# A change to a kernel

A Trainium2 kernel in raw Bass. Each change is traced through the code before it is run; then its result is given, and at the end why.

## The inputs

From the reference program:

~~~python
D_MODEL = 1024
BATCH = 1
SEQ = 128
DEPTH = 1
DEC_BATCH = 1
DEC_SEQ = 512
PAST_LEN = 128
GRID_W = 64
N_HEADS = 8
QK_NOPE = 64
QK_ROPE = 32
V_HEAD = 64
Q_LORA = 256
KV_LORA = 128
ROPE_AXIS = QK_ROPE // 2
ROPE_BASE = 10000.0
ATTN_SCALE = (QK_NOPE + QK_ROPE) ** -0.5
Q_BLOCK = 128
D_CONV = D_MODEL
CONV_W = 3
N_GROUPS = 4
EXP_PER_GROUP = 8
N_EXPERTS = N_GROUPS * EXP_PER_GROUP
TOP_K = 2
D_EXPERT = 256
EPS = 1e-6
IN_COLS = 3 * D_CONV + Q_LORA + KV_LORA + QK_ROPE + 2 * D_MODEL
kernel_name = "hybrid_dit_conv_mla_hmoe_step"
_drawn_inputs = setup_inputs
def setup_inputs(seed: int = 0) -> dict:
    key = jax.random.key(seed)
    ks = jax.random.split(key, 32)
    f32 = jnp.float32
    def nrm(k, shape, scale):
        return jax.random.normal(k, shape, f32) * scale
    def gain(k, shape):
        return 1.0 + 0.05 * jax.random.normal(k, shape, f32)
    L = DEPTH
    return {
        'x_prompt': nrm(ks[0], (BATCH, SEQ, D_MODEL), 1.0),
        'x_sample': nrm(ks[1], (DEC_BATCH, DEC_SEQ, D_MODEL), 1.0),
        'cache_ckv': nrm(ks[2], (DEC_BATCH, DEPTH, PAST_LEN, KV_LORA), 1.0),
        'cache_krope': nrm(ks[3], (DEC_BATCH, DEPTH, PAST_LEN, QK_ROPE), 1.0),
        'c': nrm(ks[4], (DEC_BATCH, D_MODEL), 1.0),
        'c_ctx': nrm(ks[5], (D_MODEL,), 1.0),
        'norm1': gain(ks[6], (L, D_MODEL)),
        'w_ada': nrm(ks[7], (L, D_MODEL, 6 * D_MODEL), D_MODEL ** -0.5),
        'b_ada': nrm(ks[8], (L, 6 * D_MODEL), 0.02),
        'w_in': nrm(ks[9], (L, D_MODEL, IN_COLS), D_MODEL ** -0.5),
        'conv_w': nrm(ks[10], (L, CONV_W, D_CONV), CONV_W ** -0.5),
        'w_conv_out': nrm(ks[11], (L, D_CONV, D_MODEL), D_CONV ** -0.5),
        'q_norm': gain(ks[12], (L, Q_LORA)),
        'w_uq': nrm(ks[13], (L, Q_LORA, N_HEADS * (QK_NOPE + QK_ROPE)), Q_LORA ** -0.5),
        'kv_norm': gain(ks[14], (L, KV_LORA)),
        'w_ukv': nrm(ks[15], (L, KV_LORA, N_HEADS * (QK_NOPE + V_HEAD)), KV_LORA ** -0.5),
        'w_o': nrm(ks[16], (L, N_HEADS * V_HEAD, D_MODEL), (N_HEADS * V_HEAD) ** -0.5),
        'w_mix_out': nrm(ks[17], (L, D_MODEL, D_MODEL), D_MODEL ** -0.5),
        'norm2': gain(ks[18], (L, D_MODEL)),
        'w_grp': nrm(ks[19], (L, D_MODEL, N_GROUPS), D_MODEL ** -0.5),
        'w_exp': nrm(ks[20], (L, D_MODEL, N_EXPERTS), D_MODEL ** -0.5),
        'w_up': nrm(ks[21], (L, N_EXPERTS, D_MODEL, D_EXPERT), D_MODEL ** -0.5),
        'w_gate': nrm(ks[22], (L, N_EXPERTS, D_MODEL, D_EXPERT), D_MODEL ** -0.5),
        'w_down': nrm(ks[23], (L, N_EXPERTS, D_EXPERT, D_MODEL), D_EXPERT ** -0.5),
        'final_norm': gain(ks[24], (D_MODEL,)),
    }
def setup_inputs(seed=0):
    import zlib
    import numpy as np
    out = dict(_drawn_inputs(seed))
    spreads = {}
    factors = {'cache_ckv': 3.464, 'cache_krope': 5.759, 'q_norm': 8.0}
    for name, (base, spread) in spreads.items():
        noise = np.random.default_rng([zlib.crc32(name.encode()), seed]).standard_normal(out[name].shape)
        drawn = base * np.exp(spread * noise) if base else spread * noise
        out[name] = __import__('jax').numpy.asarray(drawn.astype(out[name].dtype))
    for name, factor in factors.items():
        out[name] = (out[name] * factor).astype(out[name].dtype)
    return out
~~~

## The kernel

This version passes the check below. Parts that the changes do not touch are left out, as marked.

~~~python
from contextlib import ExitStack
import numpy as np
import concourse.bass as bass
from concourse import mybir
ALU = mybir.AluOpType
ACT = mybir.ActivationFunctionType
AXX = mybir.AxisListType.X
F32 = mybir.dt.float32
F32R = mybir.dt.float32r
BF16 = mybir.dt.bfloat16
U32 = mybir.dt.uint32
I32 = mybir.dt.int32
P = 128
D = 1024
KD = D // P
N_SAMPLE, N_PROMPT, N_PAST = 512, 128, 128
T = N_SAMPLE + N_PROMPT
NT = T // P
NTS = N_SAMPLE // P
HALF = T // 2
NH, NOPE, ROPE, VH = 8, 64, 32, 64
QK = NOPE + ROPE
QL, KVL = 256, 128
LAT = QL + KVL + ROPE
KEYS = N_SAMPLE + N_PAST
NKT = KEYS // P
ALLK = KEYS + N_PROMPT
SCALE = float(QK) ** -0.5
# ... lines 29 to 33 left out
PIECE = 2048
# ... lines 35 to 39 left out
X_MAX = 2 * ((2 * T // P - 1 + 1) // 2)
# ... lines 41 to 48 left out
K_MULT = K_VAL + 4 * NT
K_EVEN = K_MULT + NT - 1
K_N = K_EVEN + X_MAX // 2
def constants():
# ... lines 53 to 59 left out
    tok = np.arange(N_SAMPLE)
    ang = np.stack([(tok // GRID_W).astype(np.float32)[:, None] * inv,
                    (tok % GRID_W).astype(np.float32)[:, None] * inv], 1).astype(np.float32)
    for k, f in ((K_COS, np.cos), (K_SIN, np.sin)):
        c[:, k:k + 64] = f(ang).reshape(NTS, P, 16).transpose(1, 0, 2).reshape(P, 64)
# ... lines 65 to 73 left out
def build(nc, io):
    es = ExitStack()
    def sem(name):
        return es.enter_context(nc.semaphore(name))
    placed = []
    def sb(name, shape, dt=F32, scope=None):
        placed.append(int(np.prod(shape[1:])) * (2 if dt == BF16 else 4))
        return (scope or es).enter_context(nc.sbuf_tensor(name, shape, dt))
    H2D = nc.dram_tensor("h2_rows", [T, D], F32, kind="Internal").ap()
    YD = nc.dram_tensor("expert_rows", [2 * T, D], F32, kind="Internal").ap()
# ... lines 84 to 90 left out
    stat = sb("stat", [P, 96])
# ... lines 92 to 104 left out
    raw = [sb(f"raw{i}", [P, PIECE], scope=mixer) for i in range(4)]
    hi = [sb(f"hi{i}", [P, PIECE], F32R, scope=mixer) for i in range(2)]
    lo = [sb(f"lo{i}", [P, PIECE], F32R, scope=mixer) for i in range(2)]
    hT = [sb(f"hT{i}", [P, KD, T], F32R, scope=mixer) for i in range(2)]
    RINGS = 8 * PIECE * 4 + 2 * KD * T * 4
    part0 = ExitStack()
    x_tok = sb("x_tok", [P, NT, D], scope=part0)
    xnT = sb("xnT", [P, KD, T], scope=part0)
    sq0 = sb("sq0", [P, D], scope=part0)
    mod1 = sb("mod1", [5, 2 * D], scope=part0)
    cond2 = sb("cond2", [P, KD, 2], scope=part0)
    vecs = sb("vecs", [48, P], scope=part0)
    part0.close()
    part1 = ExitStack()
    lat = sb("lat", [P, NT + 1, LAT], scope=part1)
    cqT = [sb(f"cqT{i}", [P, 2, T], F32R, scope=part1) for i in range(2)]
    ckvT = [sb(f"ckvT{i}", [P, ALLK], F32R, scope=part1) for i in range(2)]
    qtok = [sb(f"qtok{i}", [P, NH, QK], scope=part1) for i in range(2)]
    rt = [sb(f"rt{i}", [P, NH, 2, 8], scope=part1) for i in range(4)]
    part1.close()
    oT = [sb(f"oT{i}", [P, 4, T], F32R, scope=mixer) for i in range(2)]
# ... lines 126 to 131 stand in the diff
    qn_b = sb("qn_b", [P, QL], scope=part2)
    kvn_b = sb("kvn_b", [P, KVL], scope=part2)
    part2.close()
    part3 = ExitStack()
    cT = [sb(f"cT{i}", [P, KD, T], F32R, scope=part3) for i in range(2)]
    part3c = ExitStack()
    cg_s = [sb(f"cg_s{i}", [P, T], scope=part3c) for i in range(2)]
    u = [sb(f"u{i}", [P, T + 4], scope=part3c) for i in range(2)]
    cv = [sb(f"cv{i}", [P, T + 2], scope=part3c) for i in range(2)]
    stg_c = sb("stg_c", [4, 4 * 256], scope=part3c)
    part3c.close()
    merged = sb("merged", [P, KD, T], scope=part3)
    sg = [sb(f"sg{i}", [P, T], scope=part3) for i in range(2)]
    part3.close()
# ... lines 146 to 163 left out
    lg36 = sb("lg36", [NG + NE, T])
# ... lines 165 to 176 left out
    wh = [sb(f"wh{i}", [P, PIECE], F32R) for i in range(3)]
    wl = [sb(f"wl{i}", [P, PIECE], F32R) for i in range(3)]
    gate2 = sb("gate2", [P, 2, D])
    assert sum(placed) >= RINGS
    x1 = sb("x1", [P, NT, D])
    gate1 = sb("gate1", [P, 2, D])
    sq2 = sb("sq2", [P, D])
    p7 = ExitStack()
    wr = [[sb(f"wraw{k}{i}", [P, PIECE], scope=p7) for i in range(2)] for k in range(2)]
    early = ExitStack()
    h2T = sb("h2T", [P, KD, T], scope=early)
    early.close()
    wr += [[sb(f"wraw2{i}", [P, PIECE], scope=p7) for i in range(2)]]
    p7.close()
    p8 = ExitStack()
    ya = [sb(f"ya{i}", [P, 2, D], scope=p8) for i in range(2)]
# ... lines 193 to 199 stand in the diff
        "mod_parts_in", "mod_sum", "mod_rows_w", "gate1_in", "shift2_in", "gate2_in"))
    x_in = [sem(f"x_in{i}") for i in range(NT)]
    x_again = [sem(f"x_again{i}") for i in range(NT)]
    raw_in = [sem(f"raw_in{i}") for i in range(4)]
    hi_done, lo_done, piece_used = sem("hi_done"), sem("lo_done"), sem("piece_used")
    dchain, achain = sem("dve_chain"), sem("act_chain")
    s_ukv_v = sem("w_ukv_v_in")
    s_vT, c_vT, s_cond2, s_cond = sem("vT_ps"), sem("vT_sb"), sem("cond2"), sem("cond4_rdy")
    stg_ready = sem("stg_ready")
    mod_w = [sem(f"mod_w{i}") for i in range(2)]
    s_rms0, s_xn, s_xT, s_xTe = sem("rms0"), sem("xn"), sem("xT_ps"), sem("xT_sb")
    s_m1T, s_aff, s_hhi, s_hlo = sem("mod1T_ps"), sem("h_affine"), sem("h_hi"), sem("h_lo")
    s_lat, s_rmsl, s_latn, s_lT, s_lTh, s_lTe = (sem(n) for n in (
        "lat_ps", "rms_lat", "lat_norm", "latT_ps", "latT_hi", "latT_sb"))
    s_q, s_qr, s_tq, s_tqe, s_kv, s_kve = (sem(n) for n in (
        "q_ps", "q_roped", "qT_ps", "qT_sb", "kv_ps", "kv_sb"))
    s_sc, s_mx, s_ex, s_pn, s_tp, s_pe, s_pv, s_oh, s_ol = (sem(n) for n in (
        "scores", "neg_max", "exps", "probs", "pT_ps", "pT_sb", "pv", "o_hi", "o_lo"))
# ... lines 218 to 226 left out
    s_gx, s_dx, s_mask, s_pos = sem("grp_exp"), sem("top2_exp"), sem("mask_rdy"), sem("pos_ps")
    s_tri, s_hots, s_lists, s_rdy = sem("tri_rdy"), sem("hots_rdy"), sem("lists_ps"), sem("lists_rdy")
    s_extra, s_gx_in, s_dx_in = (sem(n) for n in ("extra_rdy", "grp_shift", "top2_diff"))
    s_atg, s_ats = sem("at_g_rdy"), sem("at_s_rdy")
    s_latw = sem("lat_w")
    turns = {nc.sync: sem("sp_turns"), nc.gpsimd: sem("pool_turns"), nc.scalar: sem("act_turns")}
    w_done = [[sem(f"moe_{what}_{k}") for k in "abc"] for what in ("hi", "lo", "used")]
    wr_in = [[sem(f"moe_raw_{k}{i}") for i in range(2)] for k in "abc"]
    s_tr, s_xgh, s_xgl, s_si, s_act, s_at, s_aT, s_aTh, s_ya, s_yd, s_xg0 = (sem(n) for n in (
        "xgT_ps", "xgT_hi", "xgT_lo", "silu_up", "act_rdy", "actT_ps", "actT_sb", "actT_hi", "y_lower", "y_upper", "xg_zeroed"))
    gat, sct = ([sem(f"{n}{i}") for i in range(2)] for n in ("gathered", "scattered"))
    ya_in = [sem(f"ya_in{i}") for i in range(2)]
    y_out = [sem(f"y_out{i}") for i in range(2)]
# ... lines 240 to 247 stand in the diff
    kcol = [0, 128, 256, 384, 640, 512]
    stream = [0, 0, 0, 0, 1]
    spans = [(0, N_SAMPLE, 0), (N_SAMPLE, T, 1)]
    POOL_LO = 5
    N_ADA1 = 8
    N_LAT, N_ADA2, N_UQ, N_UKV, N_ATT, N_CONV, N_G, N_M, N_MIX = 8, 10, 14, 15, 16, 24, 40, 48, 56
    units = [(h, i) for h in range(NH) for i in range(NT)]
    def nth(j0, d):
        return j0 + (d + 1)
    def nth_dma(j0, d, each=16):
        return j0 * (each // 2) + (each // 2 * (d - d % 2) + each)
    A, B, C = range(3)
    def wait_alone(eng, sem_, value):
# ... lines 261 to 265 left out
    def sp_moe(sp):
# ... lines 267 to 272 left out
        def mod_row(st, part):
            return MODS[st:st + 1, part * D:(part + 1) * D].partition_broadcast(P)
        def load_up(kind, j0, d):
# ... lines 276 to 278 left out
            t = v3(wr[kind][d % 2], 4, 2 * DE)
            rows = slice(kind * 512, (kind + 1) * 512)
            sp.dma_start(t[:, :, 0:DE], expert(io["w_up"], e, rows)).then_inc(wr_in[kind][d % 2], 16)
            sp.dma_start(t[:, :, DE:], expert(io["w_gate"], e, rows)).then_inc(wr_in[kind][d % 2], 16)
        def load_down(j0, d):
# ... lines 284 to 286 left out
            sp.dma_start(v3(wr[C][d % 2], 2, D), expert(io["w_down"], e, slice(0, DE))).then_inc(wr_in[C][d % 2], 16)
# ... lines 288 to 292 left out
        for st in range(2):
            sp.dma_start(gain2[:, st, :], mod_row(st, 2)).then_inc(s_n2, 16)
        for st in range(2):
            sp.dma_start(shift2[:, st, :], mod_row(st, 1)).then_inc(s_sh2, 16)
# ... lines 297 to 304 left out
        for st in range(2):
            sp.dma_start(gate2[:, st, :], mod_row(st, 3)).then_inc(s_g2, 16)
        X = extra_of(sp)
# ... lines 308 to 331 left out
    def store(sp, i):
        sp.wait_ge(s_yt, i + 1)
        dst = io["y_sample"][0, i * P:(i + 1) * P, :] if i < NTS else io["y_prompt"][0]
        sp.dma_start(dst, yt[i % 2][:, :]).then_inc(y_out[i % 2], 16)
    def pool_moe(pool):
# ... lines 337 to 343 left out
        def gather(j0, d):
            p = d % 2
            index(at_g, 0, s_atg, j0, d)
            pool.indirect_dma_start(
                out=xg[p][:, :], out_offset=None, in_=H2D,
                in_offset=bass.IndirectOffsetOnAxis(ap=at_g[p][:, :], axis=0),
                bounds_check=T - 1, oob_is_err=False).then_inc(gat[p], 16)
# ... lines 351 to 353 left out
        def scatter(j0, d):
# ... lines 355 to 358 left out
            pool.indirect_dma_start(
                out=YD, out_offset=bass.IndirectOffsetOnAxis(ap=at_s[p][:, :], axis=0),
                in_=yo[p][:, :], in_offset=None, bounds_check=2 * T - 1,
# ... lines 362 to 382 left out
        X = extra_of(pool)
# ... lines 384 to 402 left out
    def pe_logits(pe, i):
        pe.wait_ge(s_wr, 32)
        pe.wait_ge(s_h2Te, i + 1)
        o = bank[6 + i // NTS][0:NG + NE, (i % NTS) * P:(i % NTS + 1) * P]
        for k in range(KD):
            x = pe.matmul(o, wrt[:, k, :], h2T[:, k, i * P:(i + 1) * P], start=(k == 0), stop=(k == KD - 1))
        if i >= NTS - 1:
            x.then_inc(s_lg, 1)
    def pe_moe(pe):
        def prod(out, st, mv, first, last):
            pe.matmul(out, st[0], mv[0], start=first, stop=False)
            pe.matmul(out, st[0], mv[1], start=False, stop=False)
            return pe.matmul(out, st[1], mv[0], start=False, stop=last)
# ... lines 416 to 421 left out
        for i in range(NT):
            pe.wait_ge(s_lge, 1 if i < NTS else 2)
# ... lines 424 to 449 left out
        def up(kind, j0, d):
# ... lines 451 to 456 left out
            wv = [v3(t[kind], 4, 2 * DE) for t in (wh, wl)]
# ... lines 458 to 468 left out
        def down(j0, d):
# ... lines 470 to 474 left out
            wv = [v3(t[C], 2, D) for t in (wh, wl)]
# ... lines 476 to 491 left out
        X = extra_of(pe)
# ... lines 493 to 498 left out
    def act_moe(act, link):
        for i in range(NT):
            act.wait_ge(s_mixe, NT + i + 1)
            link(act.activation(sq2[:, :], x1[:, i, :], ACT.Square, accum_out=stat[:, R2 + i:R2 + i + 1]))
            act.activation(stat[:, R2 + 8 + i:R2 + 9 + i], stat[:, R2 + i:R2 + i + 1], ACT.Sqrt,
                           scale=1.0 / D, bias=stat[:, 95:96]).then_inc(s_rms2, 1)
# ... lines 505 to 509 left out
        act.copy(wh[A][:, :], wr[A][0][:, :]).then_inc(w_done[0][A], 1)
        for c in range(2):
            act.wait_ge(s_lg, c + 1)
            cs = slice(0, N_SAMPLE) if c == 0 else slice(N_SAMPLE, T)
            act.copy(lg36[:, cs], bank[6 + c][0:NG + NE, 0:N_SAMPLE if c == 0 else N_PROMPT]).then_inc(s_lge, 1)
        act.wait_ge(s_gx_in, 1)
        act.activation(r_ge[:, :, :], r_gs[:, :, :], ACT.Exp).then_inc(s_gx, 1)
        act.wait_ge(wr_in[B][0], 32)
        act.copy(wh[B][:, :], wr[B][0][:, :]).then_inc(w_done[0][B], 1)
        act.wait_ge(s_dx_in, 1)
        act.activation(r5[4][:, :], r5[3][:, :], ACT.Exp).then_inc(s_dx, 1)
        act.wait_ge(wr_in[C][0], 16)
        act.copy(wh[C][:, :], wr[C][0][:, :]).then_inc(w_done[0][C], 1)
        def hi_of(kind, j0, d):
# ... lines 524 to 526 left out
            act.copy(wh[kind][:, :], wr[kind][d % 2][:, :]).then_inc(w_done[0][kind], 1)
# ... lines 528 to 532 left out
        def xg_hi(j0, d):
            act.wait_ge(s_tr, nth(j0, d))
            for b in range(2):
                x = act.copy(xgT[d % 2][0][:, 4 * b:4 * b + 4, :], v3(bank[b], 4, P))
            x.then_inc(s_xgh, 1)
        def y_half(j0, d):
# ... lines 539 to 541 left out
            act.activation(yo[d % 2][:, 0:512], bank[5][:, :], ACT.Copy,
                           scale=weights[:, bass.ds(j0 + d, 1)]).then_inc(s_ya, 1)
# ... lines 544 to 556 left out
        X = extra_of(act)
# ... lines 558 to 564 left out
        for i in range(NT):
# ... lines 566 to 568 left out
            link(act.activation(yt[i % 2][:, :], x1[:, i, :], ACT.Square, accum_out=stat[:, R3 + i:R3 + i + 1]))
            act.activation(stat[:, R3 + 8 + i:R3 + 9 + i], stat[:, R3 + i:R3 + i + 1], ACT.Sqrt,
                           scale=1.0 / D, bias=stat[:, 95:96]).then_inc(s_rms3, 1)
    def h2T_out(act, i):
        act.wait_ge(s_h2T, i + 1)
        for b in range(2):
            x = act.copy(h2T[:, 4 * b:4 * b + 4, i * P:(i + 1) * P], v3(bank[2 + 2 * (i % 2) + b], 4, P))
        x.then_inc(s_h2Te, 1)
    def dve_moe(dve, link):
# ... lines 578 to 587 left out
        link(dve.tensor_copy(lg[:, :, :], v3(bank[0], NT, NG + NE)))
        def wide(ap, n):
            return ap.unsqueeze(2).to_broadcast([P, NT, n])
        def pick(src, top, hot_, n):
            rev = cst[:, K_REV + NE - n:K_REV + NE].unsqueeze(1).to_broadcast([P, NT, n])
            t = r_t[:, 0, :, 0:n]
            link(dve.tensor_reduce(top, src, AXX, ALU.max))
            link(dve.tensor_tensor(hot_, src, wide(top, n), ALU.is_equal))
            link(dve.tensor_mul(t, hot_, rev))
            link(dve.tensor_reduce(r5[7][:, :], t, AXX, ALU.max))
# ... lines 598 to 601 left out
        link(dve.tensor_scalar(r_gh[:, :, :], r_gh[:, :, :], BIG, -BIG, ALU.mult, ALU.add))
# ... lines 603 to 605 left out
        link(dve.scalar_tensor_tensor(out=el, in0=hot[:, 0], scalar=-4 * BIG, in1=el, op0=ALU.mult, op1=ALU.add))
# ... lines 607 to 609 left out
        def picked(dst, table):
            link(dve.tensor_mul(r_t[:, :, :, :], hot[:, :, :, :], table))
            link(dve.tensor_reduce(dst, r_t[:, :, :, :], AXX, ALU.add))
# ... lines 613 to 618 left out
        link(dve.tensor_reduce(r5[5][:, :], r_ge[:, :, :], AXX, ALU.add))
# ... lines 620 to 622 left out
        link(dve.reciprocal(val[:, 0, :, 2], r5[6][:, :]))
# ... lines 624 to 626 left out
        mult = cst[:, K_MULT:K_MULT + NT - 1]
        link(dve.tensor_tensor(r_k[:, :, :], cnt.unsqueeze(2).to_broadcast([P, NE, NT - 1]),
                               mult.unsqueeze(1).to_broadcast([P, NE, NT - 1]), ALU.is_gt))
        link(dve.tensor_reduce(r_x[0][:, :], r_k[:, :, :], AXX, ALU.add))
# ... lines 631 to 637 left out
        link(dve.scalar_tensor_tensor(out=skip[:, :], in0=skip[:, :], scalar=float(NE - 1), in1=iota,
                                      op0=ALU.add, op1=ALU.subtract))
# ... lines 640 to 643 left out
        link(dve.tensor_tensor(k, flat.unsqueeze(2).to_broadcast([P, 2 * NT, NT - 1]),
                               mult.unsqueeze(1).to_broadcast([P, 2 * NT, NT - 1]), ALU.is_ge))
        link(dve.tensor_reduce(beyond.rearrange("p c t -> p (c t)"), k, AXX, ALU.add))
        picked(move, over(skip[:, :]))
        dve.scalar_tensor_tensor(out=slot, in0=beyond, scalar=-float(P), in1=place, op0=ALU.mult, op1=ALU.add)
        link(dve.scalar_tensor_tensor(out=tile, in0=place, scalar=float(P), in1=move, op0=ALU.is_ge, op1=ALU.mult))
# ... lines 650 to 665 left out
        dve.tensor_scalar(lists[:, :, :], v3(bank[7], 2, TILES), float(FAR), None, ALU.add)
        dve.tensor_copy(weights[:, :], bank[7][:, 2 * TILES:3 * TILES]).then_inc(s_rdy, 1)
        dve.tensor_scalar(r5[7][:, 0:X_MAX // 2], cst[:, K_EVEN:K_EVEN + X_MAX // 2], incl[:, NE - 1:NE], 2.0,
                          ALU.is_lt, ALU.mult)
# ... lines 670 to 672 left out
        dve.tensor_reduce(r5[6][:, 0:1], r5[7][:, 0:X_MAX // 2], AXX, ALU.add)
        link(dve.tensor_reduce(r_e[:, :], by_q, AXX, ALU.add))
# ... lines 675 to 683 left out
        def xg_lo(j0, d):
            dve.wait_ge(s_xgh, nth(j0, d))
            for b in range(2):
                x = dve.tensor_sub(xgT[d % 2][1][:, 4 * b:4 * b + 4, :], v3(bank[b], 4, P),
                                   xgT[d % 2][0][:, 4 * b:4 * b + 4, :].bitcast(F32))
            x.then_inc(s_xgl, 1)
        def act_out(j0, d):
# ... lines 691 to 693 left out
            dve.tensor_copy(actT[0][:, :, :], v3(bank[4], 2, P)).then_inc(s_aTh, 1)
            dve.wait_ge(s_aTh, nth(j0, d))
            dve.tensor_sub(actT[1][:, :, :], v3(bank[4], 2, P), actT[0][:, :, :].bitcast(F32)).then_inc(s_aT, 1)
        def y_half(j0, d):
# ... lines 698 to 700 left out
            dve.tensor_scalar(yo[d % 2][:, 512:D], bank[6][:, :], weights[:, bass.ds(j0 + d, 1)], None,
                              ALU.mult).then_inc(s_yd, 1)
# ... lines 703 to 716 left out
        X = extra_of(dve)
# ... lines 718 to 726 left out
        for i in range(NT + 1):
# ... lines 728 to 733 left out
            if i >= 1:
                n = i - 1
                dve.wait_ge(s_rms3, n + 1)
                link(dve.reciprocal(stat[:, 72 + n:73 + n], stat[:, R3 + 8 + n:R3 + 9 + n]))
                dve.scalar_tensor_tensor(out=yt[n % 2][:, :], in0=x1[:, n, :], scalar=stat[:, 72 + n:73 + n],
                                         in1=fn_b[:, :], op0=ALU.mult, op1=ALU.mult).then_inc(s_yt, 1)
    block = es.enter_context(nc.Block())
    @block.sync
    def _(sp):
# ... lines 743 to 747 left out
        def x_rows(i):
            return io["x_sample"][0, i * P:(i + 1) * P, :] if i < NTS else io["x_prompt"][0]
        for i in range(NT):
            sp.dma_start(x_tok[:, i, :], x_rows(i)).then_inc(x_in[i], 16)
        def load(n, src, k, c, i=0, step=0):
            if n >= 4:
                wait_alone(sp, lo_done, i * step + (n - 3))
            sp.dma_start(v3(raw[n % 4], k, c), src).then_inc(raw_in[n % 4], 16)
# ... lines 756 to 770 left out
        load(N_UQ, kpc(io["w_uq"][0]), 2, NH * QK)
        sp.wait_ge(lo_done, N_UKV - 3)
        for e, s_in in enumerate((raw_in[N_UKV % 4], s_ukv_v)):
            sp.dma_start(v3(raw[N_UKV % 4][:, e * 512:], NH, 64),
                         io["w_ukv"][0].rearrange("p (h s c) -> s p h c", s=2, h=NH)[e]).then_inc(s_in, 16)
        for h in range(NH):
            ada(N_ATT + h, 12 + h)
        with sp.Fori(0, 4) as it:
            for q, c0 in enumerate((C_CG, C_U, C_BG)):
# ... lines 780 to 797 left out
        for st in range(2):
            sp.dma_start(gate1[:, st, :], MODS[st:st + 1, 0:D].partition_broadcast(P)).then_inc(s_g1, 16)
# ... lines 800 to 803 left out
    def _(pool):
        def mod_store(c):
            pool.wait_ge(stg_ready, c + 1)
# ... lines 807 to 820 left out
        pool.wait_ge(stg_ready, 24)
# ... lines 822 to 837 left out
    def _(pe):
        def prod(out, st, mv, first, last):
            pe.matmul(out, st[0], mv[0], start=first, stop=False)
            pe.matmul(out, st[0], mv[1], start=False, stop=False)
            return pe.matmul(out, st[1], mv[0], start=False, stop=last)
        def prod2(outs, st, mvs, first, last):
            for o, m in zip(outs, mvs):
                pe.matmul(o, st[0], m[0], start=first, stop=False)
            for o, m in zip(outs, mvs):
                pe.matmul(o, st[0], m[1], start=False, stop=False)
            for o, m in zip(outs, mvs):
                x = pe.matmul(o, st[1], m[0], start=False, stop=last)
            return x
        def ada(n, out, i=0, step=0):
            pe.wait_ge(lo_done, i * step + (n + 1))
            wh_, wl_ = v3(hi[n % 2], KD, 256), v3(lo[n % 2], KD, 256)
# ... lines 854 to 874 left out
        for c in range(N_ADA1):
            if c >= 2:
                pe.wait_ge(stg_ready, c - 1)
            ada(c, bank[6 + c % 2][:, 0:256])
        pe.wait_ge(s_mod1, 32)
        pe.wait_ge(stg_ready, N_ADA1)
# ... lines 881 to 885 left out
        for kh in range(2):
            n = N_LAT + kh
            pe.wait_ge(lo_done, n + 1)
            wv = [v3(t, 4, LAT) for t in (hi[n % 2], lo[n % 2])]
# ... lines 890 to 900 left out
        for c in range(4):
            pe.wait_ge(stg_ready, N_ADA1 + c - 1)
            ada(N_ADA2 + c, bank[6 + c % 2][:, 0:256])
        pe.wait_ge(stg_ready, N_ADA1 + 4)
# ... lines 905 to 916 left out
        wq = [v3(t, 2, NH * QK) for t in (hi[N_UQ % 2], lo[N_UQ % 2])]
# ... lines 918 to 925 left out
        def q_turn(i):
# ... lines 927 to 929 left out
            for h in range(NH):
# ... lines 931 to 942 left out
        for hp in range(NH // 2):
# ... lines 944 to 949 left out
        for kt in range(NKT + 1):
            pe.wait_ge(s_kve, j - 3)
            prod(bank[j % 4][:, :], [t[:, kt * P:(kt + 1) * P] for t in ckvT],
                 [t[:, NH * NOPE:NH * P] for t in wkv], True, True).then_inc(s_kv if kt < NKT else piece_used, 1)
            j += 1
        def scores(n):
            h, i = units[n]
            if n >= 2:
                pe.wait_ge(s_ex, n - 1)
            qh = qT[:, h, i * P:(i + 1) * P]
            if i < NTS:
                for c in range(2):
                    x = pe.matmul(bank[2 * (n % 2) + c][:, 0:HALF], qh, kT[:, h, c * HALF:(c + 1) * HALF],
                                  start=True, stop=True)
            else:
                x = pe.matmul(bank[2 * (n % 2)][:, 0:P], qh, kT[:, h, KEYS:ALLK], start=True, stop=True)
            x.then_inc(s_sc, 1)
        def p_turn(n):
            h, i = units[n]
            pe.wait_ge(s_pn, n + 1)
            if n >= 1:
                pe.wait_ge(s_pe, n)
            for kt in range(NKT if i < NTS else 1):
                x = pe.transpose(bank[4 + kt // 4][:, (kt % 4) * P:(kt % 4 + 1) * P],
                                 prob[n % 2][:, kt * P:(kt + 1) * P], ident)
            x.then_inc(s_tp, 1)
# ... lines 976 to 989 stand in the diff
        scores(0)
        scores(1)
# ... lines 992 to 1007 stand in the diff
            for p in range(3):
                n = N_CONV + p
                pe.wait_ge(lo_done, it * 4 + (n + 1))
                wv = [v3(t, KD, 256) for t in (hi[n % 2], lo[n % 2])]
                for mm in range(2):
                    pe.wait_ge(blk_free, it * 6 + max(q - 3, 0) + 1)
                    if q == 2:
                        pe.wait_ge(stg_ready, it + 20)
                    for k in range(KD):
                        x = prod2(halves(q % 4), [t[:, k, mm * P:(mm + 1) * P] for t in wv],
                                  [[t[:, k, c * HALF:(c + 1) * HALF] for t in hT] for c in range(2)],
                                  k == 0, k == KD - 1)
                    x.then_inc(piece_used if mm else blk_done, 1)
                    q += 1
            pe.wait_ge(stg_ready, it + 20)
# ... lines 1023 to 1025 left out
        pe.wait_ge(stg_ready, 24)
        for n0, kd, mv, g in ((N_G, KD, cT, 0), (N_M, 4, oT, 1)):
            with pe.Fori(0, 2) as it:
                for mp in range(2):
                    for kind, (free, done, kk, rhs) in enumerate(((gate_free, gate_done, KD, hT),
# ... lines 1031 to 1033 left out
                        wv = [v3(t, kk, 256) for t in (hi[n % 2], lo[n % 2])]
                        for mm in range(2):
# ... lines 1036 to 1039 left out
                            for k in range(kk):
                                x = prod2(halves(2 * kind + mm), [t[:, k, mm * P:(mm + 1) * P] for t in wv],
                                          [[t[:, k, c * HALF:(c + 1) * HALF] for t in rhs] for c in range(2)],
# ... lines 1043 to 1046 left out
        for c in range(2):
            for kh in range(2):
                n = N_MIX + 2 * c + kh
                pe.wait_ge(lo_done, n + 1)
                wv = [v3(t, 4, 512) for t in (hi[n % 2], lo[n % 2])]
# ... lines 1052 to 1072 left out
    def _(act):
        links = [0]
        def link(x):
            links[0] += 1
            x.then_inc(achain, 1)
            act.wait_ge(achain, links[0])
        def split_hi(n, size, i=0, step=0):
            act.wait_ge(raw_in[n % 4], i * (4 * step) + 16 * (n // 4 + 1))
            if n >= 2:
                act.wait_ge(piece_used, i * step + (n - 1))
            act.copy(hi[n % 2][:, 0:size], raw[n % 4][:, 0:size]).then_inc(hi_done, 1)
# ... lines 1084 to 1086 left out
        for i in range(NT):
            act.wait_ge(x_in[i], 16)
            link(act.activation(sq0[:, :], x_tok[:, i, :], ACT.Square, accum_out=stat[:, i:i + 1]))
        act.wait_ge(s_tri, 3)
        act.activation(stat[:, 0:NT], stat[:, 0:NT], ACT.Sqrt, scale=1.0 / D, bias=stat[:, 95:96]).then_inc(s_rms0, 1)
        split_hi(0, PIECE)
        split_hi(1, PIECE)
        for i in range(NT):
            act.wait_ge(s_xT, i + 1)
            for b in range(2):
                x = act.copy(xnT[:, 4 * b:4 * b + 4, i * P:(i + 1) * P],
                             v3(bank[2 * (i % 3) + b], 4, P))
            x.then_inc(s_xTe, 1)
        for n in range(2, N_LAT):
            split_hi(n, PIECE)
        for kh in range(2):
            split_hi(N_LAT + kh, 4 * LAT)
        for k in range(KD):
            act.wait_ge(s_aff, k + 1)
            act.copy(hT[0][:, k, :], xnT[:, k, :]).then_inc(s_hhi, 1)
        split_hi(N_ADA2, PIECE)
        for i in range(NT):
# ... lines 1109 to 1111 left out
            link(act.activation(qtok[0][:, 0:2, :].rearrange("p a b -> p (a b)")[:, 0:128], bank[i][:, 256:384],
                                ACT.Square, accum_out=stat[:, RKV + i:RKV + i + 1]))
            link(act.activation(qtok[0][:, 0:3, :].rearrange("p a b -> p (a b)")[:, 0:256], bank[i][:, 0:256],
                                ACT.Square, accum_out=stat[:, RQ + i:RQ + i + 1]))
        for r, n in ((RQ, QL), (RKV, KVL)):
            x = act.activation(stat[:, r:r + NT], stat[:, r:r + NT], ACT.Sqrt, scale=1.0 / n, bias=stat[:, 95:96])
        x.then_inc(s_rmsl, 1)
        for c in range(1, 4):
            split_hi(N_ADA2 + c, PIECE)
        split_hi(N_UQ, 2 * NH * QK)
        act.wait_ge(s_ukv_v, 16)
        split_hi(N_UKV, NH * P)
        for i in range(NT + 1):
            b = bank[(5 + i) % 8]
            act.wait_ge(s_lT, i + 1)
            if i < NT:
                act.copy(cqT[0][:, :, i * P:(i + 1) * P], v3(b, 2, P))
            act.copy(ckvT[0][:, kcol[i]:kcol[i] + P], b[:, 256:384]).then_inc(s_lTh, 1)
        for i in range(NT):
            act.wait_ge(s_tq, i + 1)
            for b in range(2):
                x = act.copy(qT[:, 4 * b:4 * b + 4, i * P:(i + 1) * P], v3(bank[4 + 2 * (i % 2) + b], 4, P)[0:QK])
            x.then_inc(s_tqe, 1)
        j = 0
        for hp in range(NH // 2):
            for c in range(2):
                act.wait_ge(s_kv, j + 1)
                for e in range(2):
                    x = act.copy(kT[0:NOPE, 2 * hp + e, c * 384:(c + 1) * 384],
                                 bank[j % 4][e * 64:e * 64 + 64, 0:384])
                x.then_inc(s_kve, 1)
                j += 1
        for kt in range(NKT + 1):
# ... lines 1145 to 1173 stand in the diff
            for q in range(4):
                split_hi(N_CONV + 2 + q, PIECE, it, 4)
        act.sem_inc(gate_free)
        for n0, g in ((N_G, 0), (N_M, 1)):
            with act.Fori(0, 2) as it:
                for mp in range(2):
                    for mm in range(2):
                        jj = 8 * g + 2 * mp + mm
                        if mm:
                            act.wait_ge(piece_used, it * 4 + (n0 + 2 * mp + 1))
                        else:
                            act.wait_ge(gate_done, it * 2 + (4 * g + mp + 1))
                        if g or mp:
                            act.wait_ge(y_free, it * 4 + jj)
                        else:
                            act.wait_ge(y_free, it * (3 + mm) + 1)
                        for c, o in enumerate(halves(mm)):
                            x = act.activation(sg[mm][:, c * HALF:(c + 1) * HALF], o, ACT.Sigmoid)
                        x.then_inc(gate_free, 1)
                    split_hi(n0 + 2 * mp + 2, PIECE, it, 4)
                    split_hi(n0 + 2 * mp + 3, PIECE, it, 4)
        act.wait_ge(piece_used, N_M + 7)
        for k in range(KD):
            act.wait_ge(y_free, KD + k + 2)
            act.copy(hT[0][:, k, :], merged[:, k, :]).then_inc(s_mhi, 1)
        for k in range(2, 4):
            split_hi(N_MIX + k, PIECE)
        act_moe(act, link)
    @block.vector
    def _(dve):
        links = [0]
        base = [0, 0]
        def link(x):
            links[0] += 1
            x.then_inc(dchain, 1)
            dve.wait_ge(dchain, base[0] * base[1] + links[0] if base[1] else links[0])
# ... lines 1210 to 1213 left out
        def ada_out(n, c, b):
# ... lines 1215 to 1217 left out
            dve.tensor_copy(stg[c % 2][:, :], b[0:4, :]).then_inc(stg_ready, 1)
        dve.memset(stat[:, 95:96], EPS).then_inc(s_tri, 1)
# ... lines 1220 to 1229 left out
        link(dve.reciprocal(stat[:, 32:37], stat[:, 0:NT]))
        for i in range(NT):
            dve.tensor_scalar(x_tok[:, i, :], x_tok[:, i, :], stat[:, 32 + i:33 + i], None,
                              ALU.mult).then_inc(s_xn, 1)
        split_lo(0, PIECE)
        split_lo(1, PIECE)
        for c in range(N_ADA1):
            ada_out(c, c, bank[6 + c % 2][:, 0:256])
            split_lo(c + 2, PIECE if c + 2 < N_LAT else 4 * LAT)
        dve.wait_ge(s_m1T, 1)
        link(dve.tensor_copy(shsc[:, :, :], v3(bank[7], 16, 2)))
        link(dve.scalar_tensor_tensor(out=gain1[:, :, :], in0=shsc[:, 8:16, :], scalar=1.0,
                                      in1=vT[:, 16:24].unsqueeze(2).to_broadcast([P, KD, 2]),
                                      op0=ALU.add, op1=ALU.mult))
# ... lines 1244 to 1247 left out
        for k in range(KD):
            for a, z, s in spans:
                x = dve.tensor_scalar(xnT[:, k, a:z], xnT[:, k, a:z], gain1[:, k, s:s + 1], shsc[:, k, s:s + 1],
                                      ALU.mult, ALU.add)
# ... lines 1252 to 1255 left out
        split_lo(N_ADA2, PIECE)
        def rope(dst, src, i, nh):
            cos, sin = (cst[:, k + 16 * i:k + 16 * i + 16].rearrange("p (a f) -> p a f", a=2)
                        .unsqueeze(1).to_broadcast([P, nh, 2, 8]) for k in (K_COS, K_SIN))
            for r, (half, tab) in enumerate(((0, cos), (1, sin), (1, cos), (0, sin))):
                x = dve.tensor_tensor(rt[r][:, 0:nh], src[:, :, :, half, :], tab, ALU.mult)
            link(x)
            dve.tensor_sub(dst[:, :, :, 0, :], rt[0][:, 0:nh], rt[1][:, 0:nh])
            return dve.tensor_add(dst[:, :, :, 1, :], rt[2][:, 0:nh], rt[3][:, 0:nh])
# ... lines 1265 to 1268 left out
        dve.reciprocal(stat[:, 32:37], stat[:, RQ:RQ + NT])
        link(dve.reciprocal(stat[:, 37:42], stat[:, RKV:RKV + NT]))
        for i in range(NT):
            b = bank[i]
            dve.scalar_tensor_tensor(out=lat[:, i, 0:QL], in0=b[:, 0:QL], scalar=stat[:, 32 + i:33 + i],
                                     in1=qn_b[:, :], op0=ALU.mult, op1=ALU.mult)
            dve.scalar_tensor_tensor(out=lat[:, i, QL:QL + KVL], in0=b[:, QL:QL + KVL],
                                     scalar=stat[:, 37 + i:38 + i], in1=kvn_b[:, :], op0=ALU.mult, op1=ALU.mult)
            if i < NTS:
# ... lines 1278 to 1283 left out
        split_lo(N_ADA2 + 1, PIECE)
        for c in range(4):
            ada_out(N_ADA2 + c, N_ADA1 + c, bank[6 + c % 2][:, 0:256])
            if c < 2:
                split_lo(N_ADA2 + 2 + c, PIECE)
        split_lo(N_UQ, 2 * NH * QK)
        split_lo(N_UKV, NH * P)
        for i in range(NT + 1):
            b = bank[(5 + i) % 8]
            dve.wait_ge(s_lTh, i + 1)
            if i < NT:
                dve.tensor_sub(cqT[1][:, :, i * P:(i + 1) * P], v3(b, 2, P),
# ... lines 1296 to 1298 left out
            dve.tensor_copy(kT[NOPE:QK, :, kcol[i]:kcol[i] + P],
                            b[0:ROPE, 384:512].unsqueeze(1).to_broadcast([ROPE, NH, P])).then_inc(s_lTe, 1)
        for i in range(NT):
            dve.wait_ge(s_q, i + 1) if i < NT - 1 else dve.wait_ge(piece_used, N_UQ + 1)
            if i >= 2:
                dve.wait_ge(s_tq, i - 1)
            for c in range(2):
                src = v3(bank[2 * (i % 2) + c], 4, QK)
                dst = qtok[i % 2][:, 4 * c:4 * c + 4, :]
                if i < NTS:
                    dve.tensor_copy(dst[:, :, 0:NOPE], src[:, :, 0:NOPE])
                    x = rope(halfview(dst[:, :, NOPE:QK], 4), halfview(src[:, :, NOPE:QK], 4), i, 4)
                    link(x)
                else:
# ... lines 1313 to 1364 stand in the diff
        dve.sem_inc(blk_free)
        dve.sem_inc(y_free)
        LINKS_CONV = 10
        for n in range(2):
            split_lo(N_CONV + n, PIECE)
        def freed(x, n):
            x.then_inc(blk_free, 1)
            dve.wait_ge(blk_free, it * 6 + (n + 1))
        def blk_wait(p, mm):
            if mm:
                dve.wait_ge(piece_used, it * 4 + (N_CONV + p + 1))
            else:
                dve.wait_ge(blk_done, it * 3 + (p + 1))
        with dve.Fori(0, 4) as it:
            base[:] = it, LINKS_CONV
            l0 = links[0]
            for mm in range(2):
                blk_wait(0, mm)
                for c, o in enumerate(halves(mm)):
                    x = dve.tensor_copy(cg_s[mm][:, c * HALF:(c + 1) * HALF], o)
                freed(x, mm + 1)
            split_lo(N_CONV + 2, PIECE, it, 4)
            for mm in range(2):
                blk_wait(1, mm)
                o = halves(2 + mm)
                dve.tensor_mul(u[mm][:, 1:1 + HALF], o[0], cg_s[mm][:, 0:HALF])
                dve.tensor_mul(u[mm][:, 1 + HALF:1 + N_SAMPLE], o[1][:, 0:N_SAMPLE - HALF],
                               cg_s[mm][:, HALF:N_SAMPLE])
                freed(dve.tensor_mul(u[mm][:, 3 + N_SAMPLE:3 + T], o[1][:, N_SAMPLE - HALF:HALF],
                                     cg_s[mm][:, N_SAMPLE:T]), mm + 3)
                W = T + 2
                cw = [vT[:, bass.ds(it * 2 + (24 + 8 * tap + mm), 1)] for tap in range(3)]
                link(dve.tensor_scalar(cv[mm][:, :], u[mm][:, 0:W], cw[0], None, ALU.mult))
                for tap in (1, 2):
                    link(dve.scalar_tensor_tensor(out=cv[mm][:, :], in0=u[mm][:, tap:tap + W], scalar=cw[tap],
                                                  in1=cv[mm][:, :], op0=ALU.mult, op1=ALU.add))
            split_lo(N_CONV + 3, PIECE, it, 4)
            for mm in range(2):
                blk_wait(2, mm)
                o = halves(mm)
                prod_ = cg_s[mm]
                dve.tensor_mul(prod_[:, 0:HALF], o[0], cv[mm][:, 0:HALF])
                dve.tensor_mul(prod_[:, HALF:N_SAMPLE], o[1][:, 0:N_SAMPLE - HALF], cv[mm][:, HALF:N_SAMPLE])
                link(dve.tensor_mul(prod_[:, N_SAMPLE:T], o[1][:, N_SAMPLE - HALF:HALF],
                                    cv[mm][:, N_SAMPLE + 2:T + 2]))
# ... lines 1410 to 1412 left out
            split_lo(N_CONV + 4, PIECE, it, 4)
            dve.wait_ge(piece_used, it * 4 + (N_CONV + 4))
            dve.tensor_copy(stg_c[:, bass.ds(it * 256, 256)], bank[4][0:4, 0:256]).then_inc(stg_ready, 1)
            split_lo(N_CONV + 5, PIECE, it, 4)
# ... lines 1417 to 1421 left out
        for n0, g in ((N_G, 0), (N_M, 1)):
            with dve.Fori(0, 2) as it:
                base[:] = it, LINKS_GATE * g
                l0 = links[0]
                for mp in range(2):
                    split_lo(n0 + 2 * mp + 2, PIECE, it, 4)
                    for mm in range(2):
# ... lines 1429 to 1435 left out
                        for c, o in enumerate(halves(2 + mm)):
                            cs = slice(c * HALF, (c + 1) * HALF)
# ... lines 1438 to 1444 left out
                    split_lo(n0 + 2 * mp + 3, PIECE, it, 4)
# ... lines 1446 to 1452 left out
        split_lo(N_MIX + 2, PIECE)
        def add_y(c, i):
# ... lines 1455 to 1457 left out
            cs = slice(c * 512, (c + 1) * 512)
# ... lines 1459 to 1461 left out
        def scale_rows(i):
            dve.wait_ge(s_rms2, i + 1)
            link(dve.reciprocal(stat[:, 64 + i:65 + i], stat[:, R2 + 8 + i:R2 + 9 + i]))
# ... lines 1465 to 1467 left out
            dve.scalar_tensor_tensor(out=h2s[i % 2][:, :], in0=x1[:, i, :], scalar=stat[:, 64 + i:65 + i],
                                     in1=gain2[:, stream[i], :], op0=ALU.mult, op1=ALU.mult).then_inc(s_h2g, 1)
# ... lines 1470 to 1472 left out
        split_lo(N_MIX + 3, PIECE)
        dve.wait_ge(s_n2, 48)
        link(dve.scalar_tensor_tensor(out=gain2[:, :, :], in0=gain2[:, :, :], scalar=1.0,
                                      in1=norm2_b[:, :].unsqueeze(1).to_broadcast([P, 2, D]),
                                      op0=ALU.add, op1=ALU.mult))
# ... lines 1478 to 1483 left out
    es.close()
# ... lines 1485 to 1487 left out
OUTS = [("y_prompt", (1, N_PROMPT, D)), ("y_sample", (1, N_SAMPLE, D)),
        ("new_ckv", (1, 1, N_PROMPT, KVL)), ("new_krope", (1, 1, N_PROMPT, ROPE))]
def kernel(**inputs):
# ... lines 1491 to 1495 left out
    io = {name[3:]: nc.dram_tensor(name, a.shape, mybir.dt.from_np(a.dtype), kind="ExternalInput").ap()
          for name, a in arrays.items()}
    for name, shape in OUTS:
        io[name] = nc.dram_tensor(f"out_{name}", shape, F32, kind="ExternalOutput").ap()
# ... lines 1500 to 1502 left out
~~~

## The check

Each version is built for the chip and then run in the instruction-level simulator with its race detector on. The run must end, and the outputs must be finite and agree with the reference within bounds. A version can fail by a data race, a semaphore race, a deadlock, NaN or inf, wrong values, a read of memory that it has not written, or a refusal by the build. The simulator fills memory that was never written with NaN and refuses most reads of bytes that still belong to an earlier tile.

## Change 1, to the kernel above

~~~diff
--- before.py
+++ after.py
@@ -126,6 +126,7 @@
     part2 = ExitStack()
     prob = [sb(f"prob{i}", [P, KEYS], scope=part2) for i in range(2)]
     pT = sb("pT", [P, NKT, N_SAMPLE], scope=part2)
+    pT_p = sb("pT_p", [P, P], scope=part2)
     qT = sb("qT", [QK, NH, T], scope=part2)
     kT = sb("kT", [QK, NH, ALLK], scope=part2)
     V = sb("V", [P, NKT + 1, NH * VH], scope=part2)
@@ -193,7 +194,8 @@
     yt = [sb(f"yt{i}", [P, D], scope=p8) for i in range(2)]
     fn_b = sb("fn_b", [P, D], scope=p8)
     p8.close()
-    bank = [es.enter_context(nc.psum_tensor(f"bank{i}", [P, 512], F32)) for i in range(8)]
+    pair = [es.enter_context(nc.psum_tensor(f"pair{i}", [P, 1024], F32)) for i in range(4)]
+    bank = [pair[i // 2][:, i % 2 * 512:(i % 2 + 1) * 512] for i in range(8)]
     s_cst, s_vec, s_bc, s_cache, s_mod1, s_n2, s_fn = (sem(n) for n in (
         "cst_in", "vec_in", "norms_in", "cache_in", "mod1_in", "norm2_in", "fnorm_in"))
     s_parts, s_msum, s_mods, s_g1, s_sh2, s_g2 = (sem(n) for n in (
@@ -240,8 +242,10 @@
     s_x2, s_sq3, s_rms3, s_yt = sem("x2_rdy"), sem("sq3"), sem("rms3"), sem("yt_rdy")
     def v3(t, k, c):
         return t[:, 0:k * c].rearrange("p (k c) -> p k c", k=k)
-    def halves(pair, part=slice(0, P)):
-        return [bank[2 * pair + h][part, 0:HALF] for h in range(2)]
+    def halves(p):
+        return [bank[2 * p + h][:, 0:HALF] for h in range(2)]
+    def both(p):
+        return pair[p][:, :].rearrange("p (h c) -> p h c", h=2)[:, :, 0:HALF]
     w_in = io["w_in"][0]
     ID5 = cst[0:5, K_SEL:K_SEL + 2 * P]
     RQ, RKV, R2, R3 = 8, 16, 40, 56
@@ -976,14 +980,16 @@
         def pv_sample(h):
             pe.wait_ge(s_pe, h * NT + NTS)
             if h >= 1:
-                pe.wait_ge(s_ol, 2 * h)
+                pe.wait_ge(s_ol, 2 * h - 1)
             for kt in range(NKT):
                 x = pe.matmul(bank[6][0:VH, :], V[:, kt, h * VH:(h + 1) * VH], pT[:, kt, :],
                               start=(kt == 0), stop=(kt == NKT - 1))
             x.then_inc(s_pv, 1)
         def pv_prompt(h):
             pe.wait_ge(s_pe, h * NT + NT)
-            pe.matmul(bank[7][0:VH, 0:P], V[:, NKT, h * VH:(h + 1) * VH], pT[:, 0, 0:P],
+            if h >= 1:
+                pe.wait_ge(s_ol, 2 * h)
+            pe.matmul(bank[7][0:VH, 0:P], V[:, NKT, h * VH:(h + 1) * VH], pT_p[:, :],
                       start=True, stop=True).then_inc(s_pv, 1)
         pe.wait_ge(s_kve, j)
         pe.wait_ge(s_tqe, NT)
@@ -992,16 +998,17 @@
         for n, (h, i) in enumerate(units):
             if n + 2 < len(units):
                 scores(n + 2)
-            if i == 2:
+            if i == 3:
                 pe.wait_ge(stg_ready, 12 + h)
                 if h >= 1:
                     pe.wait_ge(s_ol, 2 * h)
                 ada(N_ATT + h, bank[7][:, 256:512])
             p_turn(n)
-            if i == NTS - 1:
+            if i == NTS:
                 pv_sample(h)
-            if i == NTS:
-                pv_prompt(h)
+            if i == 0 and h >= 1:
+                pv_prompt(h - 1)
+        pv_prompt(NH - 1)
         pe.wait_ge(s_ol, 2 * NH)
         with pe.Fori(0, 4) as it:
             q = 0
@@ -1145,29 +1152,45 @@
             act.wait_ge(s_kv, j + 1) if kt < NKT else act.wait_ge(piece_used, N_UKV + 1)
             act.copy(V[:, kt, :], bank[j % 4][:, :]).then_inc(s_kve, 1)
             j += 1
-        for n, (h, i) in enumerate(units):
-            if i == 1:
-                split_hi(N_ATT + h, PIECE)
+        def exps(n):
+            i, b = n % NT, n % 2
+            st = 20 + 4 * b
             act.wait_ge(s_mx, n + 1)
             if n >= 2:
                 act.wait_ge(s_tp, n - 1)
-            b = n % 2
-            st = 20 + 4 * b
             if i < NTS:
-                for c in range(2):
-                    x = act.activation(prob[b][:, c * HALF:(c + 1) * HALF], bank[2 * b + c][:, 0:HALF], ACT.Exp,
-                                       bias=stat[:, st:st + 1], scale=SCALE,
-                                       accum_out=stat[:, st + 1 + c:st + 2 + c])
+                dst, src = prob[b][:, :].rearrange("p (h c) -> p h c", h=2), both(b)
             else:
-                x = act.activation(prob[b][:, 0:P], bank[2 * b][:, 0:P], ACT.Exp, bias=stat[:, st:st + 1],
-                                   scale=SCALE, accum_out=stat[:, st + 1:st + 2])
-            x.then_inc(s_ex, 1)
-            if i == NTS:
-                r = (h % 2) * 64
-                act.wait_ge(s_pv, 2 * h + 1)
-                act.copy(oT[0][r:r + 64, h // 2, 0:N_SAMPLE], bank[6][0:VH, :]).then_inc(s_oh, 1)
-                act.wait_ge(s_pv, 2 * h + 2)
-                act.copy(oT[0][r:r + 64, h // 2, N_SAMPLE:T], bank[7][0:VH, 0:P]).then_inc(s_oh, 1)
+                dst, src = prob[b][:, 0:P], bank[2 * b][:, 0:P]
+            act.activation(dst, src, ACT.Exp, bias=stat[:, st:st + 1], scale=SCALE,
+                           accum_out=stat[:, st + 1:st + 2]).then_inc(s_ex, 1)
+        def o_hi(h, prompt):
+            r = (h % 2) * 64
+            act.wait_ge(s_pv, 2 * h + 1 + prompt)
+            if prompt:
+                x = act.copy(oT[0][r:r + 64, h // 2, N_SAMPLE:T], bank[7][0:VH, 0:P])
+            else:
+                x = act.copy(oT[0][r:r + 64, h // 2, 0:N_SAMPLE], bank[6][0:VH, :])
+            x.then_inc(s_oh, 1)
+        exps(0)
+        for n, (h, i) in enumerate(units):
+            if n + 1 < len(units):
+                exps(n + 1)
+            act.wait_ge(s_tp, n + 1)
+            if i < NTS:
+                if i == 0 and h >= 1:
+                    act.wait_ge(s_pv, 2 * h - 1)
+                act.copy(pT[:, :, i * P:(i + 1) * P], v3(pair[2], NKT, P)).then_inc(s_pe, 1)
+            else:
+                if h >= 1:
+                    act.wait_ge(s_pv, 2 * h)
+                act.copy(pT_p[:, :], bank[4][:, 0:P]).then_inc(s_pe, 1)
+            if h >= 1 and i < 2:
+                o_hi(h - 1, i)
+            if i == 1:
+                split_hi(N_ATT + h, PIECE)
+        for prompt in range(2):
+            o_hi(NH - 1, prompt)
         for n in range(2):
             split_hi(N_CONV + n, PIECE)
         with act.Fori(0, 4) as it:
@@ -1313,52 +1336,38 @@
                     x = link(dve.tensor_copy(dst, src))
             dve.engine_nop().then_inc(s_qr, 1)
         def top(n):
-            h, i = units[n]
-            b, st = n % 2, 20 + 4 * (n % 2)
+            i, b = n % NT, n % 2
+            dve.wait_ge(s_sc, n + 1)
+            if i < NTS:
+                link(dve.tensor_reduce(stat[:, 46 + b:47 + b], both(b), mybir.AxisListType.XY, ALU.max))
+            else:
+                link(dve.tensor_reduce(stat[:, 46 + b:47 + b], bank[2 * b][:, 0:P], AXX, ALU.max))
+            dve.tensor_scalar(stat[:, 20 + 4 * b:21 + 4 * b], stat[:, 46 + b:47 + b], -SCALE, None,
+                              ALU.mult).then_inc(s_mx, 1)
+        def o_lo(h, prompt):
+            r = (h % 2) * 64
+            a, z = (N_SAMPLE, T) if prompt else (0, N_SAMPLE)
+            dve.wait_ge(s_oh, 2 * h + 1 + prompt)
+            dve.tensor_sub(oT[1][r:r + 64, h // 2, a:z], bank[6 + prompt][0:VH, 0:z - a],
+                           oT[0][r:r + 64, h // 2, a:z].bitcast(F32)).then_inc(s_ol, 1)
+        top(0)
+        top(1)
+        for n, (h, i) in enumerate(units):
+            b, w = n % 2, KEYS if i < NTS else P
+            dve.wait_ge(s_ex, n + 1)
+            link(dve.reciprocal(stat[:, 48 + b:49 + b], stat[:, 21 + 4 * b:22 + 4 * b]))
+            dve.tensor_scalar(prob[b][:, 0:w], prob[b][:, 0:w], stat[:, 48 + b:49 + b], None,
+                              ALU.mult).then_inc(s_pn, 1)
+            if n + 2 < len(units):
+                top(n + 2)
+            if h >= 1 and 1 <= i < 3:
+                o_lo(h - 1, i - 1)
             if i == 1:
                 split_lo(N_ATT + h, PIECE)
-            dve.wait_ge(s_sc, n + 1)
-            if i < NTS:
-                for c in range(2):
-                    x = dve.tensor_reduce(stat[:, 42 + 2 * b + c:43 + 2 * b + c], bank[2 * b + c][:, 0:HALF],
-                                          AXX, ALU.max)
-                link(x)
-                link(dve.tensor_reduce(stat[:, 46 + b:47 + b], stat[:, 42 + 2 * b:44 + 2 * b], AXX, ALU.max))
-            else:
-                link(dve.tensor_reduce(stat[:, 46 + b:47 + b], bank[2 * b][:, 0:P], AXX, ALU.max))
-            dve.tensor_scalar(stat[:, st:st + 1], stat[:, 46 + b:47 + b], -SCALE, None,
-                              ALU.mult).then_inc(s_mx, 1)
-        top(0)
-        for n, (h, i) in enumerate(units):
-            b, st = n % 2, 20 + 4 * (n % 2)
-            if n + 1 < len(units):
-                top(n + 1)
-            dve.wait_ge(s_ex, n + 1)
-            w = KEYS if i < NTS else P
-            if i < NTS:
-                link(dve.tensor_add(stat[:, st + 3:st + 4], stat[:, st + 1:st + 2], stat[:, st + 2:st + 3]))
-                link(dve.reciprocal(stat[:, 48 + b:49 + b], stat[:, st + 3:st + 4]))
-            else:
-                link(dve.reciprocal(stat[:, 48 + b:49 + b], stat[:, st + 1:st + 2]))
-            dve.tensor_scalar(prob[b][:, 0:w], prob[b][:, 0:w], stat[:, 48 + b:49 + b], None,
-                              ALU.mult).then_inc(s_pn, 1)
-            dve.wait_ge(s_tp, n + 1)
-            if i == 0 and h >= 1:
-                dve.wait_ge(s_pv, 2 * h)
-            if i < NTS:
-                dve.tensor_copy(pT[:, 0:4, i * P:(i + 1) * P], v3(bank[4], 4, P))
-                dve.tensor_copy(pT[:, 4, i * P:(i + 1) * P], bank[5][:, 0:P]).then_inc(s_pe, 1)
-            else:
-                dve.wait_ge(s_pv, 2 * h + 1)
-                dve.tensor_copy(pT[:, 0, 0:P], bank[4][:, 0:P]).then_inc(s_pe, 1)
-            if i == 2:
+            if i == NTS:
                 ada_out(N_ATT + h, 12 + h, bank[7][:, 256:512])
-            if i == NTS:
-                r = (h % 2) * 64
-                for e, (b_, a, z) in enumerate(((6, 0, N_SAMPLE), (7, N_SAMPLE, T))):
-                    dve.wait_ge(s_oh, 2 * h + e + 1)
-                    dve.tensor_sub(oT[1][r:r + 64, h // 2, a:z], bank[b_][0:VH, 0:z - a],
-                                   oT[0][r:r + 64, h // 2, a:z].bitcast(F32)).then_inc(s_ol, 1)
+        for prompt in range(2):
+            o_lo(NH - 1, prompt)
         for t in u:
             for a in (0, 513, 643):
                 link(dve.memset(t[:, a:a + (2 if a == 513 else 1)], 0.0))
~~~

### Trace

1. The hunks, in order.
 - SBUF: adds `pT_p` [P,128] F32, 512 bytes, in `part2`, before `qT`.
 - PSUM: eight bank tensors become four `pair` tensors of 1024 F32, and `bank[i]` becomes a slice. `halves` loses its partition argument, and `both(p)` gives a [P,2,320] view.
 - PE: `pv_sample` waits `s_ol >= 2h-1`. `pv_prompt` waits `s_ol >= 2h` and reads `pT_p`. `ada` moves to i=3, `pv_sample` to i=4 and `pv_prompt(h-1)` to i=0 of the next head; `pv_prompt(7)` follows the loop.
 - ACT: runs one `exps` ahead, evacuates banks 4 and 5 into `pT`/`pT_p`, and delays `o_hi`.
 - DVE: runs two `top` ahead, delays `o_lo`, and moves `ada_out` to i=4. The pT copies leave this engine.

2. Does space or a shifted address bite? `part2` is now 5120+10240+512+20480+24576+12288+1024+512 = 74752 bytes. Below it are rings of 65536, `hT` 40960 and `oT` 20480, so 201728 in all. Tensors allocated earlier are partly left out, so the total cannot be formed; growth is 512. `part1` (34560 bytes) shares `oT`'s start and ends 14080 bytes into `part2`, inside `pT`, which ends at 15360. `pT_p` lies above it. ACT writes `pT` only after `s_tp`, which follows every `ckvT`, `qtok` and `rt` use. The `u` memsets over `kT` follow `o_lo(7,1)`, hence `s_pv` 16. No printed overlap harms.

3. Are the new operands legal? Each pair is 4096 bytes per partition, two banks; four pairs fill 16 KiB. Every matmul still writes inside one 512-column slice: 320, 128, 512 or 256 columns. `both(b)` and `v3(pair[2], 5, P)` span two banks as reads by DVE and ACT, and the Trainium skill's errata page allows a single instruction to read several banks. The XY reduction covers 2×320 values into one column. The Exp has equal [P,2,320] shapes on both sides, and its accumulator sums all 640, so the removed add of two partial sums is not needed. Printed `halves` calls pass one argument.

4. Scores, first trips: `scores(0)` and `scores(1)` fill banks 0 to 3. `top(0)` and `top(1)` raise `s_mx` to 2, and `exps(0)` raises `s_ex` to 1. PE at n=0 runs `scores(2)` after `s_ex >= 1`, so bank 0/1 readers `top(0)` and `exps(0)` are finished. ACT at n=0 runs `exps(1)`. DVE at n=0 waits `s_ex` 1, scales `prob[0]`, sets `s_pn` 1, then `top(2)` waits `s_sc` 3. At n=17, `exps(18)` waits `s_mx` 19 (`top(18)`, DVE trip 16) and `s_tp` 17, so `prob[0]` has been transposed. No cycle there.

5. Do stat columns collide? `top(n+2)` rewrites column 20+4b after `s_ex >= n+1`, so `exps(n)` has read it. `exps(n+2)` writes column 21+4b only after `top(n+2)`, which stands behind the reciprocal that reads it. Both dependent DVE pairs are linked. Clean.

6. Is `pT` reused too soon? At h=3, i=0, ACT waits `s_pv >= 5`, which is `pv_sample(2)`. For `pT_p` at h=3, i=4 it waits `s_pv >= 6`, which is `pv_prompt(2)`. The reader of `pT_p` waits `s_pe >= 20` for h=3, exactly the unit-19 copy. Banks 4/5 are rewritten by `p_turn(n)` only after `s_pe >= n`.

7. Deadlock for a middle head, h=3. PE i=0 does `p_turn(15)` then `pv_prompt(2)` after `s_pe` 15 and `s_ol` 4. ACT i=0 does `o_hi(2,0)` at `s_pv` 5; i=1 does `o_hi(2,1)` at `s_pv` 6 then `split_hi(19)`, needing piece 17 used. DVE i=1 does `o_lo(2,0)` and `split_lo(19)`; i=2 does `o_lo(2,1)`, giving `s_ol` 6. PE i=3 then has its `s_ol >= 6` and, from `ada_out` of h=2, `stg_ready` 15. Its `scores(20)` had already gone out, so `top(20)` is not held. DVE i=4 meets `ada_out(19, ...)` after PE's i=3 `ada`. The tail gives `s_pv` 15 and 16, then `s_oh` and `s_ol` 16. It drains.

8. Bank 6: `pv_sample(3)` waits `s_ol >= 5`, meaning `o_lo(2,0)` has read it, itself behind `o_hi(2,0)`. Ordered on every head.

9. Bank 7 is shared: `ada` writes columns 256:512, DVE `ada_out` reads rows 0:4 of them, `pv_prompt` writes rows 0:64 of columns 0:128. Is `ada_out(h)` finished before `pv_prompt(h)`? Middle heads: `ada_out` stands on DVE at trip 5h+4. `pv_prompt(h)` comes after `p_turn(5h+5)`, which waits `s_pn >= 5h+6`, and that increment stands behind `ada_out` on DVE. The Trainium skill's PSUM page states that the VectorE queue is strict FIFO. Ordered for h=0 to 6.

10. Last head: at n=39 DVE runs the scale that sets `s_pn` 40, skips `top` and `o_lo`, and issues `ada_out(N_ATT + 7, 19, ...)`. PE runs `p_turn(39)` on `s_pn` 40, `pv_sample(7)`, then `pv_prompt(7)` with `s_ol >= 14` and `s_pe >= 40`. `s_pe` 40 comes from ACT's copy, gated by `s_tp` 40 and `s_pv` 14. Every route back to DVE ends at the `s_pn` increment before `ada_out`. No `stg_ready >= 20` wait precedes `pv_prompt(7)`; the next is in the convolution loop. ACT's `o_hi(7,1)` read has no order with that DVE read either. The old code ran `ada_out` at i=2, ahead of the `s_pn` of i=3, which covered all heads.

11. Does that matter with disjoint columns? The Trainium skill's PSUM page says different engines on one bank and one 32-partition quadrant collide at whatever address, so a guard must go by bank. Rows 0:4 and 0:64 share quadrant 0. In time, `pv_sample(7)` puts five 512-column matmuls between `p_turn(39)` and the write, so the short DVE copy would normally finish first. An unseen staging wait in `ada_out` could delay it. No bytes coincide, so values should hold.

12. Forecast: buffers, counts and arithmetic hold, and no hang appears. The one open place is bank 7 at the last head, where PE's `pv_prompt(7)` and DVE's `ada_out` lack an ordering edge. It is likely to be reported as an unordered bank access, though a check based on bytes or on actual overlap in time would let it pass.

Verdict before the run: it fails with a data race (chance of passing: 46 in 100).

### Result

The version failed with a data race.

~~~text
PsumBankConflict: PSUM bank conflict (core 0): PE WRITE(pair3) and the earlier DVE READ(pair3) both use PSUM bank 7, partitions 0-31, and nothing orders them: the earlier instruction is DVE instruction #377 and engine PE is only synchronized with DVE instructions through #376.
Prior Instruction I-5323 : DVE TensorCopy wait:S[mod_w1]>=144 out=[dt.float32@stg1_set:[[256, 4], [1, 256]]] in=[dt.float32@pair3_set+768:[[1024, 4], [1, 256]]]  update:S[stg_ready]++1
Current Instruction I-2020 :  PE Matmult wait:S[o_lo]>=14 out=[dt.float32@pair3_set+512:[[1024, 64], [1, 128]]] in=[dt.float32@pT_p_set:[[128, 128], [1, 128]], dt.float32@V_set+3008:[[3072, 128], [1, 64]]] start_tensor_calc=True stop_tensor_calc=True tile_size=(128, 64) tile_position=(0, 0)  update:S[pv]++1
~~~

## Trying a fix

Step 10 found it: `pv_prompt(7)`, waiting `s_ol >= 14`, writes `pair3` from column 512; `ada_out(N_ATT + 7, 19, ...)`, DVE #377, reads from 768. PE knows DVE only through #376. PE can await that copy's own increment, `stg_ready` 20, here; earlier heads are ordered by step 9.

~~~diff
--- before.py
+++ after.py
@@ -1009,4 +1009,5 @@
             if i == 0 and h >= 1:
                 pv_prompt(h - 1)
+        pe.wait_ge(stg_ready, 20)
         pv_prompt(NH - 1)
         pe.wait_ge(s_ol, 2 * NH)
~~~

Before head h, `ada` waits `stg_ready` 12+h, so the last `ada_out` brings 20. With that wait the bank 7 write follows the read, and ACT's `o_hi(7,1)` follows through `s_pv` 16. DVE reaches the copy without needing `pv_prompt(7)`, and PE has issued its `ada` at n=38, so no cycle appears. No space changes. The risk left is a fault in the convolution or later, which the stopped run may have hidden. Chance of passing: 90 in 100.

The patched version passed the check.

The patched version was not run on a chip; the passing check confirms that the added edge orders the last head's bank 7 write behind the staging copy, and no later fault showed. It cures the fault: `pv_prompt(7)` and what PE issues after it now follow that one copy. No part of the change is undone.

## Why change 1 failed

The deciding rule is the one that step 11 names: accesses by different engines must be kept apart by bank and quadrant, whatever the columns. An actual overlap raises `PSUM_COLLISION` and can corrupt reads. Whether a chip would overlap here is not run; five 512-column matmuls precede the write, so it is unclear. Before the change, `ada_out` at `i == 2` stood ahead of later `s_pn` increments of the same head.

The trace in hindsight. The verdict was right, and step 10 decided it by following each route back to DVE and finding that it stops one instruction short. Step 11 supplied the bank and quadrant rule, and the result settles step 12's doubt: the check demands an ordering edge although the columns are disjoint. Step 11's "unseen staging wait" was a guess from left-out lines; the message shows it as `mod_w1` at 144. Step 11's last sentence does not follow: if the two accesses overlap on a chip, the read can return wrong data although no bytes coincide. Step 3's list of matmul widths rests partly on left-out lines and is probably incomplete, since ACT reads `bank[j % 4]` at `0:384`; that span still fits one bank. Step 10 also named ACT's `o_hi(7,1)` read as unordered with the same DVE read. The patched version lacks that gap too, since ACT waits for `s_pv` 16, which now follows `stg_ready` 20.

To carry over. When a consumer is moved past a loop's end, check the last trip separately: an order that came from the next trip's semaphore is gone there. Check PSUM order between engines by bank and quadrant, even for disjoint columns.
